# A change to a kernel

A Trainium2 kernel in Tile for eight cores. Each change is traced through the code before it is run; then its result is given, and at the end why.

## The inputs

From the reference program:

~~~python
D_MODEL = 1024
BATCH = 1
SEQ = 256
DEPTH = 2
GRID_W = 64
CTX_LEN = 256
BLOCK_Q = 128
RET_CHUNK = 128
ROPE_THETA = 10000.0
EPS = 1e-6
RET_HEADS = 8
RET_HEAD_DIM = 64
GQA_HEADS = 8
GQA_KV_HEADS = 2
GQA_HEAD_DIM = 64
GQA_GROUP = GQA_HEADS // GQA_KV_HEADS
MLA_HEADS = 8
MLA_Q_RANK = 384
MLA_KV_RANK = 256
MLA_NOPE = 64
MLA_ROPE = 32
MLA_V = 64
FFN_DIM = 2816
N_EXPERTS = 8
TOP_K = 2
EXPERT_DIM = 3584
RET_W = RET_HEADS * RET_HEAD_DIM
GQA_QW = GQA_HEADS * GQA_HEAD_DIM
GQA_KW = GQA_KV_HEADS * GQA_HEAD_DIM
L0_WIDTHS = (RET_W, RET_W, RET_W, RET_W, GQA_QW, GQA_KW, GQA_KW)
L0_IN = sum(L0_WIDTHS)
L0_SPLITS = tuple(int(v) for v in np.cumsum(L0_WIDTHS)[:-1])
L1_WIDTHS = (MLA_Q_RANK, MLA_KV_RANK, MLA_ROPE)
L1_IN = sum(L1_WIDTHS)
L1_SPLITS = tuple(int(v) for v in np.cumsum(L1_WIDTHS)[:-1])
kernel_name = "hybrid_retention_gqa_mla_moe_dit"
~~~

The reference program's inputs, by name, type and shape, before any split over the cores:

~~~text
x: bfloat16 [1, 256, 1024]
c: bfloat16 [1, 1024]
ctx: bfloat16 [1, 256, 1024]
c_ctx: bfloat16 [1024]
l0_ada_w: bfloat16 [1024, 6144]
l0_ada_b: bfloat16 [6144]
l0_norm1_g: bfloat16 [1024]
l0_norm2_g: bfloat16 [1024]
l0_w_in: bfloat16 [1024, 2816]
l0_ret_log_decay: bfloat16 [2, 8]
l0_q_norm_g: bfloat16 [64]
l0_k_norm_g: bfloat16 [64]
l0_w_out: bfloat16 [1024, 1024]
l0_ffn_w1: bfloat16 [1024, 2816]
l0_ffn_w3: bfloat16 [1024, 2816]
l0_ffn_w2: bfloat16 [2816, 1024]
l1_ada_w: bfloat16 [1024, 6144]
l1_ada_b: bfloat16 [6144]
l1_norm1_g: bfloat16 [1024]
l1_norm2_g: bfloat16 [1024]
l1_w_in: bfloat16 [1024, 672]
l1_q_lora_g: bfloat16 [384]
l1_kv_lora_g: bfloat16 [256]
l1_w_uq: bfloat16 [384, 768]
l1_w_ukv: bfloat16 [256, 1024]
l1_q_nope_g: bfloat16 [64]
l1_q_rope_g: bfloat16 [32]
l1_k_nope_g: bfloat16 [64]
l1_k_rope_g: bfloat16 [32]
l1_w_out: bfloat16 [512, 1024]
l1_router: bfloat16 [1024, 8]
l1_exp_w1: bfloat16 [8, 1024, 3584]
l1_exp_w3: bfloat16 [8, 1024, 3584]
l1_exp_w2: bfloat16 [8, 3584, 1024]
~~~

## The kernel

This version passes the check below. Parts that the changes do not touch are left out, as marked.

~~~python
import numpy as np
import concourse.bass as bass
from concourse import mybir
BF = mybir.dt.bfloat16
F32 = mybir.dt.float32
ACT = mybir.ActivationFunctionType
ALU = mybir.AluOpType
AX = mybir.AxisListType
GROUPS = [list(range(8))]
EPS = 1e-6
NE = 8
AXES = ("core_a", "core_b", "hbm")
DBG = None
def input_shard_spec():
    a = AXES
    return {
        "x": (None, a, None),
        "ctx": (None, a, None),
        "c": (None, a),
        "c_ctx": (a,),
        "l0_ada_w": (a, None),
        "l1_ada_w": (a, None),
# ... lines 23 to 29 left out
def rope_tables(rot_dim):
    n = 256
    row = np.repeat(np.arange(4), 64).astype(np.float32)
    col = np.tile(np.arange(64), 4).astype(np.float32)
    ad = rot_dim // 2
    inv = (10000.0 ** (-np.arange(0, ad, 2, dtype=np.float32) / ad)).astype(np.float32)
    ang = np.concatenate([row[:, None] * inv, col[:, None] * inv], axis=-1)
    return (np.repeat(np.cos(ang), 2, axis=1).astype(np.float32),
            np.repeat(np.sin(ang), 2, axis=1).astype(np.float32))
def kernel(tc, ins, outs):
    nc = tc.nc
    V, S, G, T, SP = nc.vector, nc.scalar, nc.gpsimd, nc.tensor, nc.sync
# ... lines 42 to 47 left out
    ENG = [mybir.EngineType.PE, mybir.EngineType.Activation, mybir.EngineType.DVE]
    pid = SP.partition_id()
    with tc.sbuf_pool(name="sb", bufs=1) as P, \
         tc.psum_pool(name="ps", bufs=1) as PS, \
         tc.manual_schedule(engines={mybir.EngineType.SP}):
        END = {"cc": 0, "xtok": 0, "vst": 0, "lgst": 0, "ada0": 1, "ada1": 1, "wqk": 1, "wtk": 1, "lg": 1, "grow": 1, "tcb": 1, "tsb": 1,
# ... lines 54 to 62 left out
        CAP = 207 * 1024
        st = [0]
        placed = []
        ESTART = [3, 3, 3, 4, 5, 6, 7.1, 7.2]
        ESLOT = [0, 1, 2, 3, 4, 5, 0, 1]
        EBYTES = 7168 + 7168 + 8192
        for e in range(NE):
            placed.append((CAP - EBYTES * (ESLOT[e] + 1), EBYTES, ESTART[e], 7 + 0.1 * e))
        def sb(shape, dt, name, end=None):
            n = 2 if dt == BF else 4
            for x in shape[1:]:
                n *= x
            n = (n + 31) // 32 * 32
            a, b = st[0], END.get(name, 8) if end is None else end
            busy = sorted((o, m) for o, m, c, d in placed if c <= b and a <= d)
            if b <= 2:
                off = CAP - n
                for o, m in sorted(busy, key=lambda t: -(t[0] + t[1])):
                    if o < off + n and off < o + m:
                        off = o - n
                off = off // 32 * 32
            else:
                off = 0
                for o, m in busy:
                    if o < off + n and off < o + m:
                        off = o + m
            if not (0 <= off and off + n <= CAP): print("FAIL", name, n, a, b, [x for x in sorted(placed) if x[2] <= b and a <= x[3]])
            assert 0 <= off and off + n <= CAP, (name, off, n)
            placed.append((off, n, a, b))
            return P.tile(shape, dt, name=name, tag=name, offset=off)
        nt_ = [0]
        def tmp(shape, dt, name):
            nt_[0] += 1
            return sb(shape, dt, f"{name}_{nt_[0]}", end=st[0])
        bcount = [0]
        brange = [0, 8]
        def bank(dt=F32, at=None, n=1):
            if at is None:
                at = brange[0] + bcount[0] % (brange[1] - brange[0])
                bcount[0] += 1
            return PS.tile([128, n * (512 if dt == F32 else 1024)], dt, name=f"bank{at}", tag=f"bank{at}_{n}", offset=2048 * at)
        def dbg(name, ap):
            if DBG is not None:
                d = nc.dram_tensor("dbg_" + name, list(ap.shape), ap.dtype)
                nc.gpsimd.dma_start(out=d[:], in_=ap)
                DBG.append("dbg_" + name)
        def after(tile_elem, src_elem, eng=None):
            (eng or G).tensor_copy(tile_elem, src_elem)
        cc = sb([128, 2], BF, "cc")
        SP.dma_start(out=cc[:, 0:1], in_=ins["c"][0].unsqueeze(1))
        S.dma_start(out=cc[:, 1:2], in_=ins["c_ctx"][:].unsqueeze(1))
        ada0 = sb([128, 6144], BF, "ada0")
        SP.dma_start(out=ada0[:, 0:2048], in_=ins["l0_ada_w"][:, 0:2048])
        xtok = sb([64, 1024], BF, "xtok")
        SP.dma_start(out=xtok[0:32, :], in_=ins["x"][0])
        SP.dma_start(out=xtok[32:64, :], in_=ins["ctx"][0])
        lg = sb([128, 2], BF, "lg")
        for i in range(2):
            SP.dma_start(out=lg[:, i:i + 1],
                         in_=ins["l0_ret_log_decay"][i:i + 1, bass.ds(pid, 1)].broadcast_to([128, 1]))
        vst = sb([128, 128], BF, "vst")
        SP.dma_start(out=vst[0:48, :], in_=ins["l0_ada_b"].rearrange("(a p) -> a p", p=128))
        SP.dma_start(out=vst[48:96, :], in_=ins["l1_ada_b"].rearrange("(a p) -> a p", p=128))
# ... lines 126 to 128 left out
        SP.dma_start(out=lgst[0:3, :], in_=ins["l1_q_lora_g"].rearrange("(a p) -> a p", p=128))
        SP.dma_start(out=lgst[3:5, :], in_=ins["l1_kv_lora_g"].rearrange("(a p) -> a p", p=128))
# ... lines 131 to 139 left out
        def head_loads(dep):
# ... lines 141 to 145 left out
            SP.dma_start(out=wtk[:, :, 128:192], in_=win[:, :, bass.ds(pid * 64 + 2048, 64)])
            SP.dma_start(out=wtk[:, :, 192:256], in_=win[:, :, bass.ds(kvg * 64 + 2560, 64)])
            SP.dma_start(out=wtk[:, :, 256:320], in_=win[:, :, bass.ds(kvg * 64 + 2688, 64)])
            SP.dma_start(out=wtk[:, :, 0:64], in_=win[:, :, bass.ds(pid * 64 + 1024, 64)])
            SP.dma_start(out=wtk[:, :, 64:128], in_=win[:, :, bass.ds(pid * 64 + 1536, 64)])
            o = 0
            for k, n in (("l0_q_norm_g", 64), ("l0_k_norm_g", 64), ("l1_q_nope_g", 64), ("l1_k_nope_g", 64),
                         ("l1_q_rope_g", 32), ("l1_k_rope_g", 32)):
                SP.dma_start(out=grow[:, o:o + n], in_=ins[k][:].unsqueeze(0).broadcast_to([128, n]))
                goff[k] = o
                o += n
            SP.dma_start(out=tcb[:], in_=cosb[:].rearrange("(t p) n -> p t n", p=128))
            SP.dma_start(out=tsb[:], in_=sinb[:].rearrange("(t p) n -> p t n", p=128))
        idf = sb([128, 128], F32, "idf")
        G.memset(idf[:], 1.0)
        G.affine_select(out=idf[:], in_=idf[:], pattern=[[-1, 128]], compare_op=ALU.is_equal, fill=0.0,
                        base=0, channel_multiplier=1)
        ident = sb([128, 128], BF, "ident")
        V.tensor_copy(ident[:], idf[:])
        one1 = sb([128, 128], BF, "one1")
        V.memset(one1[:], 1.0)
        zer = sb([128, 512], BF, "zer")
        V.memset(zer[:], 0.0)
        triU = sb([128, 128], BF, "triU")
        G.affine_select(out=triU[:], in_=one1[:], pattern=[[1, 128]], compare_op=ALU.is_gt, fill=0.0, base=0, channel_multiplier=-1)
        triE = sb([8, 3, 8], BF, "triE")
        G.affine_select(out=triE[:, 0:2, :], in_=one1[0:8, 0:16].rearrange("p (a e) -> p a e", a=2), pattern=[[0, 2], [1, 8]],
                        compare_op=ALU.is_gt, fill=0.0, base=0, channel_multiplier=-1)
        G.affine_select(out=triE[:, 2, :], in_=one1[0:8, 0:8], pattern=[[1, 8]],
                        compare_op=ALU.is_equal, fill=0.0, base=0, channel_multiplier=-1)
        iot = sb([128, 512], mybir.dt.float16, "iot")
        G.iota(iot[:], pattern=[[1, 512]], base=1, channel_multiplier=0, allow_small_or_imprecise_dtypes=True)
        onesd = sb([128, 128], BF, "onesd")
        V.memset(onesd[:], 1.0 / 1024)
        I32 = mybir.dt.int32
        def rsqrt(dst, src):
            shp = list(src.shape)
            yi = tmp(shp, I32, "yi")
            V.tensor_scalar(yi[:], src.bitcast(I32), -0.5, float(0x5f375a86), op0=ALU.mult, op1=ALU.add)
            y = yi[:].bitcast(F32)
            t = tmp(shp, F32, "yt")
            for i in range(2):
                V.tensor_tensor(out=t[:], in0=y, in1=y, op=ALU.mult)
                V.scalar_tensor_tensor(t[:], t[:], -0.5, src, op0=ALU.mult, op1=ALU.mult)
                V.scalar_tensor_tensor(dst if i == 1 else y, t[:], 1.5, y, op0=ALU.add, op1=ALU.mult)
        ccf = sb([128, 2], F32, "ccf")
        V.tensor_copy(ccf[:], cc[:])
        cth = sb([128, 2], F32, "cth")
        S.activation(cth[:], ccf[:], ACT.Tanh, scale=0.5)
        ch = sb([128, 2], F32, "ch")
        V.tensor_scalar(ch[:], ccf[:], 0.5, None, op0=ALU.mult)
        scf = sb([128, 2], F32, "scf")
        V.scalar_tensor_tensor(scf[:], cth[:], 1.0, ch[:], op0=ALU.add, op1=ALU.mult)
        sc = sb([128, 2, 2], BF, "sc")
        V.tensor_copy(sc[:, 0, :], scf[:])
        V.tensor_tensor(out=sc[:, 1, :], in0=scf[:], in1=sc[:, 0, :], op=ALU.subtract)
        pv = bank(BF)
        T.transpose(pv[:, 0:128], vst[:], ident[:])
        vt = sb([128, 128], F32, "vt")
        V.tensor_copy(vt[:], pv[:, 0:128])
        pl = bank(BF)
        T.transpose(pl[:, 0:5], lgst[:], ident[0:5, 0:5])
        lgn = sb([128, 5], F32, "lgn")
        V.tensor_copy(lgn[:], pl[:, 0:5])
        def ada_part(rhs, psum, w, j0, j1):
            for j in range(j0, j1):
                T.matmul(psum[:, 4 * (j - j0):4 * (j - j0) + 4], lhsT=w[:, j * 128:(j + 1) * 128],
                         rhs=rhs[:].rearrange("p z t -> p (z t)"), start=True, stop=True)
        def allgather(dst, src, pattern):
            with tc.collective(replica_groups=GROUPS, shared_outs=[dst], sems=1) as cc_:
                (recv,) = cc_.sems
                n = cc_.remote_dma_broadcast_einops(dst, src, remote_sem=recv, repeat=pattern)
                cc_.wait_inc(recv, n, acquire=[dst])
        def alltoall(dst, src, pattern):
            with tc.collective(replica_groups=GROUPS, shared_outs=[dst], sems=1) as cc_:
                (recv,) = cc_.sems
                n = cc_.remote_dma_broadcast_einops(dst, src, remote_sem=recv, rearrange=pattern)
                cc_.wait_inc(recv, n, acquire=[dst])
        def warm_pe(n, src, at):
            wz = tmp([128, 128], BF, "wz")
            G.memset(wz[:], 0.0)
            after(wz[0:1, 0:1], src)
            pb = bank(at=at)
            for _ in range(n):
                T.matmul(pb[:], lhsT=wz[:], rhs=zer[:], start=True, stop=True)
        mod = [sb([128, 48, 2], F32, "mod0"), sb([128, 48, 2], F32, "mod1")]
        W = {}
        def weight_loads(dep):
# ... lines 234 to 255 left out
        def ada_exchange(parts, tag, rhs, fin=True):
# ... lines 257 to 268 left out
            if tag == "a":
                head_loads(pa[0:1, 0:1])
            allgather(pg[:], pa[:], "R p f -> S p R f")
            def finish():
                sm = sb([128, ncol], F32, "sm" + tag)
                V.tensor_reduce(sm[:], pg[:].rearrange("p r f -> p f r"), axis=AX.X, op=ALU.add)
                off = 0
                for (l, w, j0, j1) in parts:
                    n = j1 - j0
                    V.tensor_tensor(out=mod[l][:, j0:j1, :], in0=sm[:, off:off + 2 * n].rearrange("p (j t) -> p j t", t=2),
                                    in1=vt[:, 48 * l + j0:48 * l + j1].unsqueeze(2).broadcast_to([128, n, 2]), op=ALU.add)
                    off += 2 * n
            if not fin:
# ... lines 282 to 285 left out
        def mk_gain(l, i):
            j = 8 + 24 * i
            V.scalar_tensor_tensor(gsc[l][i][:], mod[l][:, j:j + 8, :], 1.0,
                                   vt[:, 96 + 16 * l + 8 * i:104 + 16 * l + 8 * i].unsqueeze(2).broadcast_to([128, 8, 2]),
                                   op0=ALU.add, op1=ALU.mult)
        mk_gain(0, 0)
        px = bank(BF)
        for k in range(8):
            T.transpose(px[:, k * 64:(k + 1) * 64], xtok[:, k * 128:(k + 1) * 128], ident[0:64, 0:64])
        xT = sb([128, 8, 64], F32, "xT")
        V.tensor_copy(xT[:], px[:, 0:512].rearrange("p (k t) -> p k t", t=64))
        def split(hi, lo, src):
            S.copy(hi, src)
            V.tensor_tensor(out=lo, in0=src, in1=hi, op=ALU.subtract)
        def norm_mod(dst, src, l, i, nt, tg, gain_first=True, pm=None):
            if pm is None:
                sq = tmp([128, 8, nt], BF, "sq" + tg)
                S.activation(sq[:], src, ACT.Square)
                pm = bank()
                for k in range(8):
                    T.matmul(pm[:, 0:nt], lhsT=onesd[:], rhs=sq[:, k, :], start=(k == 0), stop=(k == 7))
            ms = tmp([128, nt], F32, "ms" + tg)
            V.tensor_scalar(ms[:], pm[:, 0:nt], EPS, None, op0=ALU.add)
            r = tmp([128, nt], F32, "r" + tg)
            rsqrt(r[:], ms[:])
            xg = tmp([128, 8, nt], F32, "xg" + tg)
            s0 = mod[l][:, 24 * i:24 * i + 8, :]
            g0 = gsc[l][i][:]
            if nt == 64:
                v4 = lambda a: a.rearrange("p k (a t) -> p k a t", a=2)
                bc = lambda a: a.unsqueeze(3).broadcast_to([128, 8, 2, 32])
            else:
                v4 = lambda a: a
                bc = lambda a: a[:, :, 0:1].broadcast_to([128, 8, 32])
            rb = r[:].unsqueeze(1).broadcast_to([128, 8, nt])
            if gain_first:
                G.tensor_tensor(out=v4(xg[:]), in0=v4(src), in1=bc(g0), op=ALU.mult)
                V.tensor_tensor(out=xg[:], in0=xg[:], in1=rb, op=ALU.mult)
            else:
                V.tensor_tensor(out=xg[:], in0=src, in1=rb, op=ALU.mult)
                V.tensor_tensor(out=v4(xg[:]), in0=v4(xg[:]), in1=bc(g0), op=ALU.mult)
            V.tensor_tensor(out=v4(dst), in0=v4(xg[:]), in1=bc(s0), op=ALU.add)
        def residual(dst, psum, prev, gate, nt, sq, pm, k0, k1, kb=0):
            d, p, g = dst[:, k0:k1, :], psum[:, nt * (k0 - kb):nt * (k1 - kb)], gate[:, k0:k1]
            if nt == 64:
                V.tensor_tensor(out=d.rearrange("p k (a t) -> p k a t", a=2), in0=p.rearrange("p (k a t) -> p k a t", a=2, t=32), in1=g, op=ALU.mult)
            else:
                V.tensor_tensor(out=d, in0=p.rearrange("p (k t) -> p k t", t=nt), in1=g, op=ALU.mult)
            V.tensor_tensor(out=d, in0=d, in1=prev[:, k0:k1, :], op=ALU.add)
            S.activation(sq[:, k0:k1, :], d, ACT.Square)
            if pm is not None:
                for k in range(k0, k1):
                    T.matmul(pm[:, 0:nt], lhsT=onesd[:], rhs=sq[:, k, :], start=(k == 0), stop=(k == 7))
        hf = sb([128, 8, 64], F32, "hf")
        h1 = sb([128, 2, 8, 64], BF, "h1")
# ... lines 341 to 345 left out
        hA = sb([128, 2, 8, 2, 8, 32], BF, "hA")
        with tc.collective(replica_groups=GROUPS, shared_outs=[hA[:]], sems=4) as cc_:
            for a in range(2):
                for z in range(2):
                    n = cc_.remote_dma_broadcast_einops(hA[:, z, :, a], h1[:, z, :, 32 * a:32 * a + 32], remote_sem=cc_.sems[2 * z + a],
                                                        repeat="R p k t -> S p k R t")
            after(ada0[0:1, 2048:2049], h1[0:1, 1, 7, 63:64])
            SP.dma_start(out=ada0[:, 2048:6144], in_=ins["l0_ada_w"][:, 2048:6144])
            after(ada1[0:1, 0:1], h1[0:1, 1, 7, 63:64])
            SP.dma_start(out=ada1[:], in_=ins["l1_ada_w"][:])
            for a in range(2):
                for z in range(2):
                    cc_.wait_inc(cc_.sems[2 * z + a], n, acquire=[hA[:, z, :, a]])
        st[0] = 1
        sc2 = sb([128, 2, 2], BF, "sc2", end=1)
        def late_ada(dep):
            after(sc2[0:1, 0, 0:1], dep, V)
            V.tensor_copy(sc2[:], sc[:])
            return ada_exchange([(0, ada0, 16, 48)], "b", [sc2], fin=False)
# ... lines 365 to 384 left out
        V.tensor_tensor(out=dA[:], in0=dA[:], in1=t2[:], op=ALU.add)
# ... lines 386 to 388 left out
        V.tensor_tensor(out=dB[:], in0=t1[:], in1=t2[:], op=ALU.add)
# ... lines 390 to 401 left out
        def tok_lhs(hall, z, k, i):
            return hall[:, z, k].rearrange("p a r t -> p (a r t)")[:, 128 * i:128 * i + 128]
        ZK = [(z, k) for z in range(2) for k in range(8)]
# ... lines 405 to 417 left out
        def scale_rows(i0, i1):
            c = slice(2 * i0, 2 * i1)
            V.tensor_scalar(qs[:, c], qs[:, c], EPS, None, op0=ALU.add)
            rsqrt(qr[:, c], qs[:, c])
            V.tensor_tensor(out=aqk[:, i0:i1], in0=rp[:, i0:i1],
                            in1=qr[:, c].rearrange("p (i z) -> p i z", z=2).unsqueeze(3).broadcast_to([128, i1 - i0, 2, 64]), op=ALU.mult)
            for i in range(i0, i1):
                T.transpose(pq[:, i * 128:(i + 1) * 128], aqk[:, i].rearrange("p z d -> p (z d)"), idf[:])
            t = slice(128 * i0, 128 * i1)
            V.tensor_copy(aqT[:, t], pq[0:64, t])
            S.copy(akT[:, t], pq[64:128, t])
# ... lines 429 to 499 left out
        def gscore(i, at):
            lo, hi = lohi(i)
            w = 128 * (hi - lo)
            pS = bank(at=at)
            T.matmul(pS[:, 0:w], lhsT=aqT[:, 128 * i:128 * i + 128], rhs=akT[:, 128 * lo:128 * hi], start=True, stop=True)
            V.tensor_reduce(nms[:, i:i + 1], pS[:, 0:w], axis=AX.X, op=ALU.max, negate=True)
            S.activation(prob[:, i, 0:w], pS[:, 0:w], ACT.Exp, bias=nms[:, i:i + 1], accum_out=sums[:, i:i + 1])
        def rscore_c(m, at):
            pB = bank(at=at)
            T.matmul(pB[:], lhsT=rkT[:, 256 + 128 * m:384 + 128 * m], rhs=rqT[:], start=True, stop=True)
            V.tensor_tensor(out=sdc[:, m, 0:256], in0=pB[:, 0:256], in1=dB[:, m, :], op=ALU.mult)
            V.tensor_tensor(out=sdc[:, m, 256:512], in0=pB[:, 256:512], in1=dA[:, m, :], op=ALU.mult)
# ... lines 512 to 551 left out
            on = sb([128, 4, 64], F32, "on")
# ... lines 553 to 572 left out
        EW = []
        def load_expert(dep):
            e = len(EW)
            o = CAP - EBYTES * (ESLOT[e] + 1)
            w1 = P.tile([128, 8, 448], BF, name=f"ew1_{e}", tag=f"ew1_{e}", offset=o)
            w3 = P.tile([128, 8, 448], BF, name=f"ew3_{e}", tag=f"ew3_{e}", offset=o + 7168)
            w2 = P.tile([128, 4, 1024], BF, name=f"ew2_{e}", tag=f"ew2_{e}", offset=o + 14336)
            EW.append((w1, w3, w2))
            if dep is not None:
                after(w1[0:1, 0, 0:1], dep)
            SP.dma_start(out=w1[:], in_=ins["l1_exp_w1"][e].rearrange("(k p) n -> p k n", p=128))
            SP.dma_start(out=w3[:], in_=ins["l1_exp_w3"][e].rearrange("(k p) n -> p k n", p=128))
            SP.dma_start(out=w2[:, 0:3, :], in_=ins["l1_exp_w2"][e][0:384, :].rearrange("(k p) n -> p k n", p=128))
            SP.dma_start(out=w2[:, 3, :], in_=ins["l1_exp_w2"][e][320:448, :])
        st[0] = 2
        def gate_bc(l, j, nt):
            g = mod[l][:, 8 * j:8 * j + 8, :]
            if nt == 64:
                return g.unsqueeze(3).broadcast_to([128, 8, 2, 32])
            return g[:, :, 0:1].broadcast_to([128, 8, 32])
# ... lines 593 to 599 left out
        G.tensor_tensor(out=s2f[:, 1], in0=mod[0][:, 24:32, :], in1=s2f[:, 0], op=ALU.subtract)
        ps2 = bank(at=3)
        FT = ((0, 128), (128, 128), (256, 96))
# ... lines 603 to 661 left out
        with tc.collective(replica_groups=GROUPS, shared_outs=[h[:] for hh in hB for h in hh] + [rB[:]], sems=5) as cc_:
# ... lines 663 to 668 left out
            for u in range(2):
                for z in range(2):
                    cc_.wait_inc(cc_.sems[2 * u + z], n, acquire=[hB[u][z][:]])
            cc_.wait_inc(cc_.sems[4], n, acquire=[rB[:]])
        st[0] = 3
        for _ in range(3):
# ... lines 675 to 707 left out
        with tc.collective(replica_groups=GROUPS, shared_outs=[f[:] for f in fr], sems=4) as cc_:
            for p in range(4):
# ... lines 710 to 717 left out
                if p > 0:
                    cc_.wait_inc(cc_.sems[p - 1], n, acquire=[fr[p - 1][:]])
            cc_.wait_inc(cc_.sems[3], n, acquire=[fr[3][:]])
        sq2 = sb([128, 8, 64], BF, "sq2", end=4)
        xg2 = sb([128, 8, 64], F32, "xgl", end=4)
# ... lines 723 to 725 left out
        def piece_sum(p):
            pz = bank(at=p)
            for r in range(8):
                for z in range(2):
                    T.matmul(pz[:, 0:128], lhsT=ident[:], rhs=fr[p][:, r, z].rearrange("p k t -> p (k t)"),
                             start=(r == 0 and z == 0), stop=(r == 7 and z == 1))
            k = slice(2 * p, 2 * p + 2)
            gb = gsc[1][0][:, k, :].unsqueeze(3).broadcast_to([128, 2, 2, 32])
            residual(x2, pz, x1, gate_bc(0, 5, 64), 64, sq2, None, 2 * p, 2 * p + 2, 2 * p)
            V.tensor_tensor(out=v4(xg2[:, k]), in0=v4(x2[:, k]), in1=gb, op=ALU.mult)
            split(h3[:, 0, k, :], h3[:, 1, k, :], xg2[:, k])
        def piece_front(p):
            for k in (2 * p, 2 * p + 1):
                for z in range(2):
                    T.matmul(pl1[0:64, 0:384], lhsT=h3[:, z, k, :], rhs=wi1[:, k, 0:384], start=(k == 0 and z == 0), stop=(k == 7 and z == 1))
                    T.matmul(pl2[0:64, 0:288], lhsT=h3[:, z, k, :], rhs=wi1[:, k, 384:672], start=(k == 0 and z == 0), stop=(k == 7 and z == 1))
        with tc.manual_schedule(engines={mybir.EngineType.SP, mybir.EngineType.PE}):
            piece_sum(0)
            for p in range(1, 4):
# ... lines 745 to 747 left out
            for k in range(8):
                T.matmul(pm3[0:64, 0:1], lhsT=sq2[:, k, :], rhs=onesd[:, 0:1], start=(k == 0), stop=(k == 7))
            piece_front(3)
        ms3 = sb([64, 1], F32, "ms3", end=4)
# ... lines 752 to 759 left out
        SP.dma_start(out=wo1[:], in_=ins["l1_w_out"].rearrange("(r p) n -> p r n", p=128))
        with tc.manual_schedule(engines={mybir.EngineType.SP, mybir.EngineType.PE, mybir.EngineType.DVE, mybir.EngineType.Activation}):
            u3 = sb([64, 672], F32, "u3", end=4)
            V.scalar_tensor_tensor(u3[:, 0:384], pl1[0:64, 0:384], r3[:], sWb[:, 0:384], op0=ALU.mult, op1=ALU.add)
# ... lines 764 to 767 left out
            after(s4b[0:1, 0, 0:1], r3[0:1, 0:1])
            G.tensor_copy(s4b[:], mod[1][:, 24:32, 0:1].broadcast_to([128, 8, 32]))
            psr = bank(at=3)
            for k in range(8):
                T.matmul(psr[0:32, 0:8], lhsT=s4b[:, k, :], rhs=rtf[:, k, :], start=(k == 0), stop=(k == 7))
            ps4 = [bank(at=h) for h in range(2)]
            for k in range(8):
                T.transpose(ps4[k // 4][0:32, 128 * (k % 4):128 * (k % 4) + 128], s4b[:, k, :], idf[:])
            lss = sb([64, 3], F32, "lss")
            junk = sb([64, 384], BF, "junk")
# ... lines 778 to 801 left out
            for k in range(6):
                T.transpose(pt6[:, 64 * k:64 * k + 64], lat[:, 128 * k:128 * k + 128], idf[0:64, 0:64])
            latf = sb([128, 6, 64], F32, "latf")
            lq = sb([128, 2, 3, 32], BF, "lq", end=5)
            lkv = sb([128, 2, 2, 64], BF, "lkv", end=5)
            lkr = sb([96, 2, 64], BF, "lkr", end=5)
            gl = lambda k0, k1, n: lgn[:, k0:k1].unsqueeze(2).broadcast_to([128, k1 - k0, n])
            p3v = lambda k0, k1: pt6[:, 64 * k0:64 * k1].rearrange("p (k t) -> p k t", t=64)
            V.tensor_tensor(out=latf[:, 3:5, :], in0=p3v(3, 5), in1=gl(3, 5, 64), op=ALU.mult)
# ... lines 811 to 817 left out
            for h in range(2):
                S.copy(s4r[:, 512 * h:512 * h + 512], ps4[h][0:32, :])
        lA = sb([128, 2, 2, 2, 8, 32], BF, "lA")
        lQ = sb([128, 2, 3, 8, 32], BF, "lQ", end=5)
        lK = sb([96, 2, 2, 8, 32], BF, "lK", end=5)
        with tc.collective(replica_groups=GROUPS, shared_outs=[lA[:], lQ[:], lK[:]], sems=4) as cc_:
            for z in range(2):
                n = cc_.remote_dma_broadcast_einops(lA[:, z], lkv[:, z].rearrange("p k (a t) -> p k a t", a=2), remote_sem=cc_.sems[z],
                                                    repeat="R p k a t -> S p k a R t")
            n = cc_.remote_dma_broadcast_einops(lQ[:].rearrange("p z k r t -> p (z k) r t"), lq[:].rearrange("p z k t -> p (z k) t"),
                                                remote_sem=cc_.sems[2], repeat="R p k t -> S p k R t")
            n = cc_.remote_dma_broadcast_einops(lK[64:96].rearrange("p z a r t -> p (z a) r t"),
                                                lkr[64:96].rearrange("p z (a t) -> p (z a) t", a=2),
                                                remote_sem=cc_.sems[3], repeat="R p k t -> S p k R t")
            for z in range(2):
                cc_.wait_inc(cc_.sems[z], n, acquire=[lA[:, z]])
            cc_.wait_inc(cc_.sems[2], n, acquire=[lQ[:]])
            cc_.wait_inc(cc_.sems[3], n, acquire=[lK[64:96]])
        st[0] = 5
        load_expert(lA[0:1, 0, 0, 0, 0, 0:1])
# ... lines 838 to 853 left out
        V.tensor_copy(qro[:], pq1[:, 0:192].rearrange("p (i d) -> p i d", d=96)[:, :, 64:96])
        S.copy(nq[:, 2:6, :], pkv[:].rearrange("p (i d) -> p i d", d=128)[:, :, 0:64])
        mv1 = sb([128, 4, 64], BF, "mv1")
        S.copy(mv1[:], pkv[:].rearrange("p (i d) -> p i d", d=128)[:, :, 64:128])
        warm_pe(19, nq[0:1, 0, 0:1], 5)
        nsq = sb([128, 6, 64], F32, "nsq")
        V.tensor_tensor(out=nsq[:], in0=nq[:], in1=nq[:], op=ALU.mult)
        rsq = sb([128, 2, 32], F32, "rsq")
        V.tensor_tensor(out=rsq[:], in0=qro[:], in1=qro[:], op=ALU.mult)
# ... lines 863 to 873 left out
        gr = growf[:, goff["l1_q_rope_g"]:goff["l1_q_rope_g"] + 32]
        V.tensor_scalar(gN[:, 0:2, :], gq.unsqueeze(1).broadcast_to([128, 2, 64]), sc96, None, op0=ALU.mult)
        V.tensor_copy(gN[:, 2:6, :], gk.unsqueeze(1).broadcast_to([128, 4, 64]))
        qC = sb([128, 2, 32], F32, "qC")
        qS = sb([128, 2, 32], F32, "qS")
        grb = gr.unsqueeze(1).broadcast_to([128, 2, 32])
        V.scalar_tensor_tensor(qC[:], tmm[:, :, 0:32], sc96, grb, op0=ALU.mult, op1=ALU.mult)
        V.scalar_tensor_tensor(qS[:], tmm[:, :, 32:64], sc96, grb, op0=ALU.mult, op1=ALU.mult)
        V.tensor_tensor(out=nq[:], in0=nq[:], in1=nr[:, 0:6].unsqueeze(2).broadcast_to([128, 6, 64]), op=ALU.mult)
        qcat = sb([128, 2, 96], F32, "qcat")
        kn = sb([128, 4, 64], F32, "kn")
        V.tensor_tensor(out=qcat[:, :, 0:64], in0=nq[:, 0:2, :], in1=gN[:, 0:2, :], op=ALU.mult)
        V.tensor_tensor(out=kn[:], in0=nq[:, 2:6, :], in1=gN[:, 2:6, :], op=ALU.mult)
        V.tensor_tensor(out=qro[:], in0=qro[:], in1=nr[:, 6:8].unsqueeze(2).broadcast_to([128, 2, 32]), op=ALU.mult)
        qrs = sb([128, 2, 32], F32, "qrs")
        V.tensor_tensor(out=qrs[:], in0=qro[:], in1=qS[:], op=ALU.mult)
        V.tensor_tensor(out=qro[:], in0=qro[:], in1=qC[:], op=ALU.mult)
        e2 = lambda a, e: a.rearrange("p i (d e) -> p i d e", e=2)[:, :, :, e]
        V.tensor_tensor(out=e2(qcat[:, :, 64:96], 0), in0=e2(qro[:], 0), in1=e2(qrs[:], 1), op=ALU.subtract)
        V.tensor_tensor(out=e2(qcat[:, :, 64:96], 1), in0=e2(qro[:], 1), in1=e2(qrs[:], 0), op=ALU.add)
        pqt = bank()
        for i in range(2):
            T.transpose(pqt[0:96, 128 * i:128 * i + 128], qcat[:, i, :], idf[:])
        pkt = bank()
        for i in range(4):
            T.transpose(pkt[0:64, 128 * i:128 * i + 128], kn[:, i, :], idf[:])
        mqT = sb([96, 256], F32, "mqT")
        V.tensor_copy(mqT[:], pqt[0:96, 0:256])
        mkT = sb([96, 512], F32, "mkT")
        S.copy(mkT[0:64, :], pkt[0:64, 0:512])
        G.tensor_tensor(out=mkT[64:96, :], in0=fl(lK[64:96, 0]), in1=fl(lK[64:96, 1]), op=ALU.add)
        pO1, rs1 = attend(lambda i: mqT[:, 128 * i:128 * i + 128], mkT, mv1, 2, lambda i: (0, 4), "ma", BF)
        mo = sb([128, 2, 2, 64], BF, "mo")
        V.tensor_tensor(out=mo[:], in0=pO1[:, 0:128].rearrange("p (i d) -> p i d", d=64).unsqueeze(2).broadcast_to([128, 2, 2, 64]),
                        in1=rs1[:].unsqueeze(2).unsqueeze(3).broadcast_to([128, 2, 2, 64]), op=ALU.mult)
        pmo = bank(BF)
        for i in range(2):
            T.transpose(pmo[:, 128 * i:128 * i + 128], mo[:, i].rearrange("p u d -> p (u d)"), ident[:])
        moS = sb([128, 8, 32], BF, "moS")
        V.tensor_copy(moS[:], pmo[:, 0:256].rearrange("p (s t) -> p s t", t=32))
        st[0] = 6
        moR = sb([128, 8, 32], BF, "moR")
        alltoall(moR[:], moS[:], "R p S f -> S p R f")
        load_expert(moR[0:1, 0, 0:1])
        x3 = sb([128, 8, 32], F32, "x3")
        sq3 = sb([128, 8, 32], BF, "sq3", end=6)
        xg4 = sb([128, 8, 32], F32, "xg4_", end=6)
        pm4 = bank()
        with tc.manual_schedule(engines={mybir.EngineType.SP, mybir.EngineType.PE, mybir.EngineType.DVE, mybir.EngineType.Activation}):
            mc = sb([128, 4, 32], BF, "mc", end=6)
            for u, cp in ((0, V.tensor_copy), (1, S.copy)):
                cp(mc[64 * u:64 * u + 64], moR[64 * u:64 * u + 64].rearrange("p (m u) t -> p m u t", u=2)[:, :, u])
            for j in range(8):
                if j % 4 == 0:
                    pw1 = bank()
                for r in range(4):
                    T.matmul(pw1[:, 32 * (j % 4):32 * (j % 4) + 32], lhsT=wo1[:, r, 128 * j:128 * j + 128], rhs=mc[:, r, :],
                             start=(r == 0), stop=(r == 3))
                if j % 4 == 3:
                    kk = slice(j - 3, j + 1)
                    residual(x3, pw1, x2[:, :, 0:32], gate_bc(1, 2, 32), 32, sq3, None, j - 3, j + 1, j - 3)
                    V.tensor_tensor(out=xg4[:, kk], in0=x3[:, kk], in1=gsc[1][1][:, kk, 0:1].broadcast_to([128, 4, 32]), op=ALU.mult)
            for k in range(8):
                T.matmul(pm4[0:32, 0:1], lhsT=sq3[:, k, :], rhs=onesd[:, 0:1], start=(k == 0), stop=(k == 7))
            dbg("x3", x3[:])
            ms4 = sb([32, 1], F32, "ms4", end=6)
            V.tensor_scalar(ms4[:], pm4[0:32, 0:1], EPS, None, op0=ALU.add)
# ... lines 941 to 946 left out
            for k in range(8):
                T.transpose(ptk[0:32, 128 * k:128 * k + 128], xg4[:, k, :], idf[:])
            lgt = sb([32, 8], F32, "lgt")
            V.scalar_tensor_tensor(lgt[:], plg[0:32, 0:8], r4[:], sRb[:], op0=ALU.mult, op1=ALU.add)
# ... lines 951 to 977 left out
        gA = sb([128, 2, 2, 8], F32, "gA", end=7.3)
        hT = sb([128, 2, 1024], BF, "hT", end=7)
        with tc.collective(replica_groups=GROUPS, shared_outs=[gA[:], hT[:]], sems=4) as cc_:
            for z in range(2):
                n = cc_.remote_dma_broadcast_einops(gA[:, z].rearrange("p a e -> p (a e)"),
                                                    gm[16 * z:16 * z + 16].rearrange("p a e -> p (a e)"), remote_sem=cc_.sems[z],
                                                    repeat="R p f -> S (R p) f")
            for z in range(2):
                n = cc_.remote_dma_broadcast_einops(hT[:, z, :], hK[16 * z:16 * z + 16, :], remote_sem=cc_.sems[2 + z],
                                                    repeat="R p f -> S (R p) f")
            for z in range(2):
                cc_.wait_inc(cc_.sems[z], n, acquire=[gA[:, z]])
            for z in range(2):
                cc_.wait_inc(cc_.sems[2 + z], n, acquire=[hT[:, z, :]])
        pu = [bank(at=f) for f in range(4)]
        pgy = [bank(at=4, n=2), bank(at=6, n=2)]
        for b_ in pu:
            T.matmul(b_[:], lhsT=zer[:, 0:128], rhs=zer[:], start=True, stop=True)
        for b_ in pgy:
            for h in range(2):
                T.matmul(b_[:, 512 * h:512 * h + 512], lhsT=zer[:, 0:128], rhs=zer[:], start=True, stop=True)
        brange[:] = [4, 8]
        st[0] = 7
        mkb = sb([128, 2, 8], BF, "mkb", end=7)
        V.tensor_copy(mkb[:], gA[:, :, 1, :])
        pps, pps2, pc8, poff = pu
        for z in range(2):
            T.matmul(pc8[0:8, 0:1], lhsT=mkb[:, z, :], rhs=one1[:, 0:1], start=(z == 0), stop=(z == 1))
        cntB = sb([8, 128], BF, "cntB", end=7)
        V.tensor_copy(cntB[:], pc8[0:8, 0:1].broadcast_to([8, 128]))
        T.matmul(pps[:, 0:16], lhsT=triU[:], rhs=mkb[:].rearrange("p z e -> p (z e)"), start=True, stop=False, skip_group_check=True)
        T.matmul(pps[:, 8:16], lhsT=one1[:], rhs=mkb[:, 0, :], start=False, stop=False, skip_group_check=True)
        T.matmul(pps2[:, 0:16], lhsT=triU[:], rhs=mkb[:].rearrange("p z e -> p (z e)"), start=True, stop=False, skip_group_check=True)
        T.matmul(pps2[:, 8:16], lhsT=one1[:], rhs=mkb[:, 0, :], start=False, stop=True, skip_group_check=True)
        T.matmul(pps[:, 0:16], lhsT=cntB[:], rhs=triE[:, 0:2, :].rearrange("p z e -> p (z e)"), start=False, stop=True, skip_group_check=True)
        T.matmul(poff[0:1, 0:16], lhsT=cntB[:, 0:1], rhs=triE[:, 1:3, :].rearrange("p z e -> p (z e)"), start=True, stop=True)
        oi = sb([1, 16], I32, "oi", end=7)
        V.tensor_copy(oi[:, 0:8], poff[0:1, 0:8])
        V.tensor_scalar(oi[:, 8:16], poff[0:1, 8:16], 1.0, None, op0=ALU.max)
        pm1 = sb([128, 2, 8], F32, "pm1", end=7.3)
        V.scalar_tensor_tensor(pm1[:], pps[:, 0:16].rearrange("p (z e) -> p z e", z=2), 1.0, gA[:, :, 1, :], op0=ALU.add, op1=ALU.mult)
        s1 = sb([128, 2], F32, "s1_", end=7.3)
        s2 = sb([128, 2], F32, "s2_", end=7.3)
        V.tensor_reduce(s2[:], pm1[:], axis=AX.X, op=ALU.max)
        V.tensor_reduce(s1[:], pm1[:], axis=AX.X, op=ALU.add)
        V.tensor_tensor(out=s1[:], in0=s1[:], in1=s2[:], op=ALU.subtract)
        rk1 = sb([128, 2, 8], F32, "rk1", end=7)
        V.scalar_tensor_tensor(rk1[:], pps2[:, 0:16].rearrange("p (z e) -> p z e", z=2), 1.0, gA[:, :, 1, :], op0=ALU.add, op1=ALU.mult)
        offs = nc.values_load_multi_w_load_instructions(
            oi[0:1, 0:8], engines=ENG[1:], min_val=0, max_val=512,
            skip_runtime_bounds_check_because="prefix sums of the counts of 512 routed slots")[1]
        cnts = nc.values_load_multi_w_load_instructions(
            oi[0:1, 8:16], engines=ENG, min_val=1, max_val=256,
            skip_runtime_bounds_check_because="an expert takes each of the 256 tokens at most once, clamped to 1")[1]
        xg = []
        Sels = [sb([128, 2, 256], BF, f"Sel{i}", end=7) for i in range(3)]
        def gather(e):
            Sel = Sels[e % 3]
            V.tensor_scalar(Sel[:, 0, :], iot[:, 0:256], rk1[:, 0, e:e + 1], None, op0=ALU.is_equal)
            V.tensor_scalar(Sel[:, 1, :], iot[:, 0:256], rk1[:, 1, e:e + 1], None, op0=ALU.is_equal)
            T.move_shape([T.shape_register(e)], [[(1, cnts[e])]])
            S.move_shape([S.shape_register(e)], [[(1, cnts[e]), (256, 4)]])
            V.move_shape([V.shape_register(e)], [[(1, cnts[e]), (256, 4)]])
            xe = sb([128, 2, 4, 256], BF, f"xg{e}", end=7 + 0.1 * e)
            xg.append(xe)
            for h in range(2):
                pg = pgy[h]
                for k in range(4):
                    for z in range(2):
                        T.matmul(pg[:, 256 * k:256 * k + 256].shape_from_register(T.shape_register(e)),
                                 lhsT=hT[:, z, 512 * h + 128 * k:512 * h + 128 * k + 128],
                                 rhs=Sel[:, z, :].shape_from_register(T.shape_register(e)), start=(z == 0), stop=(z == 1))
                eng = (S, V)[h]
                o_ = xe[:, h].shape_from_register(eng.shape_register(e))
                i_ = pg[:].rearrange("p (k s) -> p k s", k=4).shape_from_register(eng.shape_register(e))
                if h == 0:
                    S.activation(o_, i_, ACT.Copy)
                else:
                    V.tensor_copy(o_, i_)
        SGT = sb([128, 4, 256], BF, "SGT")
        def gate_matrix():
            gg = sb([128, 2, 8], F32, "gg", end=7.3)
            g1 = sb([128, 2], F32, "g1_", end=7.3)
            g2 = sb([128, 2], F32, "g2_", end=7.3)
            V.tensor_tensor(out=gg[:], in0=pm1[:], in1=s2[:].unsqueeze(2).broadcast_to([128, 2, 8]), op=ALU.is_equal)
            V.tensor_tensor(out=gg[:], in0=gg[:], in1=gA[:, :, 0, :], op=ALU.mult)
            V.tensor_reduce(g2[:], gg[:], axis=AX.X, op=ALU.add)
            V.tensor_reduce(g1[:], gA[:, :, 0, :], axis=AX.X, op=ALU.add)
            V.tensor_tensor(out=g1[:], in0=g1[:], in1=g2[:], op=ALU.subtract)
            SG = sb([128, 2, 512], BF, "SG", end=7.3)
            SGb = sb([128, 2, 512], BF, "SGb", end=7.3)
            for z in range(2):
                G.tensor_scalar(SG[:, z, :], iot[:], s1[:, z:z + 1], g1[:, z:z + 1], op0=ALU.is_equal, op1=ALU.mult)
                G.tensor_scalar(SGb[:, z, :], iot[:], s2[:, z:z + 1], g2[:, z:z + 1], op0=ALU.is_equal, op1=ALU.mult)
            G.tensor_tensor(out=SG[:], in0=SG[:], in1=SGb[:], op=ALU.add)
            pst = pu[3][:].bitcast(BF)
            for q in range(4):
                for z in range(2):
                    T.transpose(pst[:, 256 * q + 128 * z:256 * q + 128 * z + 128], SG[:, z, 128 * q:128 * q + 128], ident[:])
            S.copy(SGT[:].rearrange("p q t -> p (q t)"), pst)
        py = pgy
        ys = [sb([128, 4, 768], BF, f"ys{i}") for i in range(2)]
        th = [sb([128, 256], BF, f"eth{i}", end=7.9) for i in range(4)]
        ea = [sb([128, 4, 256], BF, f"ea{i}", end=7.9) for i in range(2)]
        for i in range(2):
            G.memset(ea[i][0:64, 3, :], 0.0)
        def sreg(e):
            return T.shape_register(e)
        def up(e):
            w1, w3, w2 = EW[e]
            for f in range(4):
                c = (0, 128, 256, 320)[f]
                lo = 64 if f == 3 else 0
                for z, w in ((0, w1), (1, w3)):
                    for k in range(8):
                        T.matmul(pu[f][:, 256 * z:256 * z + 256].shape_from_register(sreg(e)), lhsT=w[:, k, c:c + 128],
                                 rhs=xg[e][:, k // 4, k % 4, :].shape_from_register(sreg(e)), start=(k == 0), stop=(k == 7))
                S.activation(th[f][lo:128, :], pu[f][lo:128, 0:256], ACT.Silu)
                V.tensor_tensor(out=ea[e % 2][lo:128, f, :], in0=th[f][lo:128, :], in1=pu[f][lo:128, 256:512], op=ALU.mult)
        def down(e):
            w1, w3, w2 = EW[e]
            for k in range(8):
                c = 256 * (k % 4)
                for f in range(4):
                    T.matmul(py[k // 4][:, c:c + 256].shape_from_register(sreg(e)), lhsT=w2[:, f, 128 * k:128 * k + 128],
                             rhs=ea[e % 2][:, f, :].shape_from_register(sreg(e)), start=(f == 0), stop=(f == 3))
            S.copy(ys[0][:, :, bass.ds(offs[e], 256)], py[0][:].rearrange("p (k s) -> p k s", k=4))
            V.tensor_copy(ys[1][:, :, bass.ds(offs[e], 256)], py[1][:].rearrange("p (k s) -> p k s", k=4))
            st[0] = 7 + 0.1 * (e + 1)
            if len(EW) < NE:
                load_expert(None)
        for e in range(4):
            gather(e)
        up(0)
        for e in range(4, NE):
            gather(e)
        for e in range(1, NE):
            up(e)
            down(e - 1)
            if e == 3:
                gate_matrix()
        down(NE - 1)
        st[0] = 8
        ysT = sb([128, 4, 1024], BF, "ysT")
        for q in range(4):
            pt = bank(BF, at=q)
            for k in range(8):
                T.transpose(pt[:, 128 * k:128 * k + 128], ys[k // 4][:, k % 4, 128 * q:128 * q + 128], ident[:])
            if q % 2 == 0:
                S.copy(ysT[:, q, :], pt[:])
            else:
                V.tensor_copy(ysT[:, q, :], pt[:])
        yo = sb([128, 8, 8, 2, 16], BF, "yo")
        brange[:] = [0, 8]
        for k2 in range(4):
            pt = bank(at=4 + k2)
            for k in (2 * k2, 2 * k2 + 1):
                for q in range(4):
                    T.matmul(pt[:, 256 * (k % 2):256 * (k % 2) + 256], lhsT=ysT[:, q, 128 * k:128 * k + 128], rhs=SGT[:, q, :],
                             start=(q == 0), stop=(q == 3))
                src = pt[:, 256 * (k % 2):256 * (k % 2) + 256].rearrange("p (z s t) -> p s z t", z=2, t=16)
                if k % 2 == 0:
                    S.copy(yo[:, :, k], src)
                else:
                    V.tensor_copy(yo[:, :, k], src)
        yr = sb([128, 8, 8, 32], BF, "yr")
        alltoall(yr[:], yo[:].rearrange("p s k z t -> p s k (z t)"), "R p S k t -> S p R k t")
        pyz = bank()
        for r in range(8):
            T.matmul(pyz[:, 0:256], lhsT=ident[:], rhs=yr[:, r].rearrange("p k t -> p (k t)"), start=(r == 0), stop=(r == 7))
        xo = sb([128, 8, 32], F32, "xo")
        V.tensor_tensor(out=xo[:], in0=pyz[:, 0:256].rearrange("p (k t) -> p k t", t=32), in1=gate_bc(1, 5, 32), op=ALU.mult)
        xob = sb([128, 8, 32], BF, "xob")
        V.tensor_tensor(out=xob[:], in0=xo[:], in1=x3[:], op=ALU.add)
        pxo = bank(BF)
        for k in range(8):
            T.transpose(pxo[0:32, 128 * k:128 * k + 128], xob[:, k, :], ident[:])
        xot = sb([32, 1024], BF, "xot")
        V.tensor_copy(xot[:], pxo[0:32, :])
        xall = sb([32, 8, 1024], BF, "xall")
        allgather(xall[:], xot[:], "R p f -> S p R f")
        SP.dma_start(out=out.rearrange("(r t) d -> t r d", t=32), in_=xall[:])
~~~

## The check

Each version is built for the chip and then run in the instruction-level simulator with its race detector on. The run must end, and the outputs must be finite and agree with the reference within bounds. A version can fail by a data race, a semaphore race, a deadlock, NaN or inf, wrong values, a read of memory that it has not written, or a refusal by the build. The simulator fills memory that was never written with NaN and refuses most reads of bytes that still belong to an earlier tile. Tile gives a tile its slot at its first write; tiles of one tag take their slots in the order in which the code first writes them, while other ready work may be reordered; a deadlock over slots is found when the kernel is built.

## Change 1, to the kernel above

~~~diff
--- before.py
+++ after.py
@@ -164,7 +164,7 @@
         V.tensor_copy(ident[:], idf[:])
         one1 = sb([128, 128], BF, "one1")
         V.memset(one1[:], 1.0)
-        zer = sb([128, 512], BF, "zer")
+        zer = sb([128, 512], BF, "zer", end=6)
         V.memset(zer[:], 0.0)
         triU = sb([128, 128], BF, "triU")
         G.affine_select(out=triU[:], in_=one1[:], pattern=[[1, 128]], compare_op=ALU.is_gt, fill=0.0, base=0, channel_multiplier=-1)
@@ -175,7 +175,7 @@
                         compare_op=ALU.is_equal, fill=0.0, base=0, channel_multiplier=-1)
         iot = sb([128, 512], mybir.dt.float16, "iot")
         G.iota(iot[:], pattern=[[1, 512]], base=1, channel_multiplier=0, allow_small_or_imprecise_dtypes=True)
-        onesd = sb([128, 128], BF, "onesd")
+        onesd = sb([128, 128], BF, "onesd", end=6)
         V.memset(onesd[:], 1.0 / 1024)
         I32 = mybir.dt.int32
         def rsqrt(dst, src):
@@ -915,7 +915,7 @@
         moR = sb([128, 8, 32], BF, "moR")
         alltoall(moR[:], moS[:], "R p S f -> S p R f")
         load_expert(moR[0:1, 0, 0:1])
-        x3 = sb([128, 8, 32], F32, "x3")
+        x3 = sb([128, 8, 32], F32, "x3", end=6)
         sq3 = sb([128, 8, 32], BF, "sq3", end=6)
         xg4 = sb([128, 8, 32], F32, "xg4_", end=6)
         pm4 = bank()
@@ -996,6 +996,15 @@
         for b_ in pgy:
             for h in range(2):
                 T.matmul(b_[:, 512 * h:512 * h + 512], lhsT=zer[:, 0:128], rhs=zer[:], start=True, stop=True)
+        xs = sb([128, 8, 33], F32, "xs", end=6)
+        G.tensor_copy(xs[:, :, 0:32], x3[:])
+        G.tensor_copy(xs[:, :, 32:33], mod[1][:, 40:48, 0:1])
+        x3r = sb([128, 8, 33], F32, "x3r", end=6)
+        alltoall(x3r[:], xs[:], "R p S f -> S p R f")
+        x3z = sb([128, 3, 128], F32, "x3z", end=7.3)
+        for z in range(2):
+            G.tensor_copy(x3z[:, z].rearrange("p (r t) -> p r t", t=16), x3r[:, :, 16 * z:16 * z + 16])
+        G.tensor_copy(x3z[:, 2], x3r[:, 0, 32:33].broadcast_to([128, 128]))
         brange[:] = [4, 8]
         st[0] = 7
         mkb = sb([128, 2, 8], BF, "mkb", end=7)
@@ -1030,9 +1039,9 @@
             oi[0:1, 8:16], engines=ENG, min_val=1, max_val=256,
             skip_runtime_bounds_check_because="an expert takes each of the 256 tokens at most once, clamped to 1")[1]
         xg = []
-        Sels = [sb([128, 2, 256], BF, f"Sel{i}", end=7) for i in range(3)]
+        Sels = [sb([128, 2, 256], BF, f"Sel{i}", end=7) for i in range(2)]
         def gather(e):
-            Sel = Sels[e % 3]
+            Sel = Sels[e % 2]
             V.tensor_scalar(Sel[:, 0, :], iot[:, 0:256], rk1[:, 0, e:e + 1], None, op0=ALU.is_equal)
             V.tensor_scalar(Sel[:, 1, :], iot[:, 0:256], rk1[:, 1, e:e + 1], None, op0=ALU.is_equal)
             T.move_shape([T.shape_register(e)], [[(1, cnts[e])]])
@@ -1055,6 +1064,7 @@
                 else:
                     V.tensor_copy(o_, i_)
         SGT = sb([128, 4, 256], BF, "SGT")
+        x3T = sb([128, 3, 128], F32, "x3T")
         def gate_matrix():
             gg = sb([128, 2, 8], F32, "gg", end=7.3)
             g1 = sb([128, 2], F32, "g1_", end=7.3)
@@ -1075,6 +1085,9 @@
                 for z in range(2):
                     T.transpose(pst[:, 256 * q + 128 * z:256 * q + 128 * z + 128], SG[:, z, 128 * q:128 * q + 128], ident[:])
             S.copy(SGT[:].rearrange("p q t -> p (q t)"), pst)
+            for z in range(3):
+                T.transpose(pu[2][:, 128 * z:128 * z + 128], x3z[:, z], idf[:])
+            V.tensor_copy(x3T[:].rearrange("p z f -> p (z f)"), pu[2][:, 0:384])
         py = pgy
         ys = [sb([128, 4, 768], BF, f"ys{i}") for i in range(2)]
         th = [sb([128, 256], BF, f"eth{i}", end=7.9) for i in range(4)]
@@ -1127,33 +1140,35 @@
                 S.copy(ysT[:, q, :], pt[:])
             else:
                 V.tensor_copy(ysT[:, q, :], pt[:])
-        yo = sb([128, 8, 8, 2, 16], BF, "yo")
-        brange[:] = [0, 8]
-        for k2 in range(4):
-            pt = bank(at=4 + k2)
-            for k in (2 * k2, 2 * k2 + 1):
+        yo = [sb([128, 1024], BF, f"yo{z}") for z in range(2)]
+        yr = [sb([128, 8, 128], BF, f"yr{z}") for z in range(2)]
+        xob = [sb([128, 128], BF, f"xob{z}") for z in range(2)]
+        xall = [sb([128, 8, 128], BF, f"xall{z}") for z in range(2)]
+        xo = sb([128, 2, 128], F32, "xo")
+        for z in range(2):
+            for h in range(2):
+                pt = bank(at=4 + 2 * z + h)
                 for q in range(4):
-                    T.matmul(pt[:, 256 * (k % 2):256 * (k % 2) + 256], lhsT=ysT[:, q, 128 * k:128 * k + 128], rhs=SGT[:, q, :],
+                    T.matmul(pt[:], lhsT=SGT[:, q, 128 * z:128 * z + 128], rhs=ysT[:, q, 512 * h:512 * h + 512],
                              start=(q == 0), stop=(q == 3))
-                src = pt[:, 256 * (k % 2):256 * (k % 2) + 256].rearrange("p (z s t) -> p s z t", z=2, t=16)
-                if k % 2 == 0:
-                    S.copy(yo[:, :, k], src)
+                if h == 0:
+                    S.copy(yo[z][:, 0:512], pt[:])
                 else:
-                    V.tensor_copy(yo[:, :, k], src)
-        yr = sb([128, 8, 8, 32], BF, "yr")
-        alltoall(yr[:], yo[:].rearrange("p s k z t -> p s k (z t)"), "R p S k t -> S p R k t")
-        pyz = bank()
-        for r in range(8):
-            T.matmul(pyz[:, 0:256], lhsT=ident[:], rhs=yr[:, r].rearrange("p k t -> p (k t)"), start=(r == 0), stop=(r == 7))
-        xo = sb([128, 8, 32], F32, "xo")
-        V.tensor_tensor(out=xo[:], in0=pyz[:, 0:256].rearrange("p (k t) -> p k t", t=32), in1=gate_bc(1, 5, 32), op=ALU.mult)
-        xob = sb([128, 8, 32], BF, "xob")
-        V.tensor_tensor(out=xob[:], in0=xo[:], in1=x3[:], op=ALU.add)
-        pxo = bank(BF)
-        for k in range(8):
-            T.transpose(pxo[0:32, 128 * k:128 * k + 128], xob[:, k, :], ident[:])
-        xot = sb([32, 1024], BF, "xot")
-        V.tensor_copy(xot[:], pxo[0:32, :])
-        xall = sb([32, 8, 1024], BF, "xall")
-        allgather(xall[:], xot[:], "R p f -> S p R f")
-        SP.dma_start(out=out.rearrange("(r t) d -> t r d", t=32), in_=xall[:])
+                    V.tensor_copy(yo[z][:, 512:1024], pt[:])
+        with tc.collective(replica_groups=GROUPS, shared_outs=[t_[:] for t_ in yr + xall], sems=4) as cc_:
+            for z in range(2):
+                n = cc_.remote_dma_broadcast_einops(yr[z][:], yo[z][:].rearrange("p (s f) -> p s f", s=8), remote_sem=cc_.sems[z],
+                                                    rearrange="R p S f -> S p R f")
+            for z in range(2):
+                cc_.wait_inc(cc_.sems[z], n, acquire=[yr[z][:]])
+                pyz = bank(at=z)
+                for r in range(8):
+                    T.matmul(pyz[:, 0:128], lhsT=ident[:], rhs=yr[z][:, r, :], start=(r == 0), stop=(r == 7))
+                V.tensor_tensor(out=xo[:, z], in0=pyz[:, 0:128], in1=x3T[:, 2], op=ALU.mult)
+                V.tensor_tensor(out=xob[z][:], in0=xo[:, z], in1=x3T[:, z], op=ALU.add)
+                n2 = cc_.remote_dma_broadcast_einops(xall[z][:], xob[z][:], remote_sem=cc_.sems[2 + z], repeat="R p f -> S p R f")
+            for z in range(2):
+                cc_.wait_inc(cc_.sems[2 + z], n2, acquire=[xall[z][:]])
+        ov = out.rearrange("(r z p) d -> z r p d", z=2, p=16)
+        for z in range(2):
+            SP.dma_start(out=ov[z], in_=xall[z][:].rearrange("(r p) c f -> r p (c f)", p=16))
~~~

### Trace

1. The hunks, in order.
- `zer`, `onesd` and `x3` get `end=6`, so their bytes may be reused by tiles made from `st[0]` 7.
- New at `st[0] = 6`: `xs` [128,8,33] F32, `x3r` of the same shape, an `alltoall` with one semaphore, and `x3z` [128,3,128] F32 with `end=7.3`.
- `Sels` shrinks from 3 to 2, and `gather` uses `e % 2`.
- `x3T` [128,3,128] F32 is added. `gate_matrix` transposes `x3z` through `pu[2]` (bank 2, columns 0:384).
- The tail is rewritten: `yo`, `yr`, `xob` and `xall` become pairs, `xo` is [128,2,128], banks 4 to 7 and 0 to 1 are used, one collective has four semaphores, and there are two output DMAs.

2. Does anything printed use the shortened tiles after 6? The last read of `zer` is the loop over `pgy`, before `st[0] = 7`. The last printed read of `onesd` is the `pm4` matmul at 6. The old late read of `x3`, `in1=x3[:]`, is removed, and the remaining one is `G.tensor_copy(xs[:, :, 0:32], x3[:])` at 6. Lines 951 to 977 are left out, but they also stand before `st[0] = 7`. A tile placed later on those bytes waits for these readers through Tile's tracking. Closed by the position of these reads.

3. Space. `xs` and `x3r` take 8*33*4 = 1056 bytes each, and `x3z` and `x3T` take 1536 each. At 7 the growth is 1536 + 1536 = 3072, against savings of 1024 (`x3`), 1024 (`zer`), 256 (`onesd`) and 1024 (one `Sel`), which is 3328. The net is 256 bytes less. At 6 the growth is 3648 bytes; the total cannot be formed from the printed lines. At 8 the pairs total 4096 + 4096 + 512 + 4096 + 1024 = 13824 bytes, against 28160 before.

4. Values of the exchange. Pattern `"R p S f -> S p R f"` gives core s `x3r[p, R, f] = xs_R[p, s, f]`: feature 128s+p for the 32 tokens of core R. Column 32 holds `mod[1][:, 40 + s, 0]`, the gate that `gate_bc(1, 5, 32)` gave before. Both parts of `xs` are written by GpSimd from SBUF, which it may read. All 33 columns are written before the send.

5. Token order. `x3z[:, z]` puts token 32r+16z+t at column 16r+t. `gA` places row `gm[16 * z + p]` of core R at partition 16R+p by `"R p f -> S (R p) f"`, which is the same order. `x3r[:, 0, 32:33].broadcast_to([128, 128])` is the gate, constant over columns, so its transpose is the gate along the free dimension on every partition. Consistent.

6. Is `x3z` alive in `gate_matrix`? It is called at e = 3 after `down(2)`, which sets `st[0] = 7 + 0.1 * 3`, the 7.3 that `gg` and `SG` also use. New tiles there see `c <= b and a <= d` with d = 7.3, so `x3z` is not overlapped.

7. Bank 2. The transposes write 384 fp32 columns, within 512. `up(3)` has written `pu[2]` and its readers are earlier; `up(4)` starts each group with `start=(k == 0)`. Does the lost written state break an accumulation? The group of z = 0 finishes its eight k before z = 1 begins, and no group is open across `gate_matrix`. Columns beyond an expert's count may now hold finite `x3` or gate values; they reach `th` and `ea`, but `down` reads only the register's count. The bank is shared between TensorE, ScalarE and VectorE on one tile, so Tile orders the accesses.

8. Two `Sel` slots. `gather(2)` rewrites `Sels[0]` after the matmuls of `gather(0)`. It is the same tile, so the write-after-read is tracked; only overlap is lost.

9. Combine. For z, h: `pt[:]` is [128 tokens, 512 features] = `SGT[:, q, 128z:128z+128]` transposed times `ysT[:, q, 512h:...]`, summed over q 0..3. K is the slot in both. One bank each: 4, 5, 6, 7. These held `pgy`, whose last readers are the `ys` copies that feed `ysT`. ScalarE fills columns 0:512 of `yo[z]` and VectorE 512:1024, each from its own bank.

10. Final collective. z = 0: `yr[0][p, R, f]` is core R's partial for feature 128s+f. Eight identity matmuls sum it in bank 0, then VectorE multiplies by `x3T[:, 2]` and adds `x3T[:, 0]`. Only one input of the multiply is PSUM, which the Trainium skill's PSUM page requires. `xob[0]` then goes out on `sems[2]`. z = 1 uses bank 1 and `sems[1]`, `sems[3]`. Can one wait take another's increments? Each of the four transfers has its own semaphore, so no. Can it block? All `yr` sends precede every wait, and of this collective's arrivals the data of the `xall` send of z needs only `yr[z]`. No cycle is seen.

11. PSUM tags: banks 0 and 1 were BF tiles `pt` at `at=q`; their readers are the `ysT` copies, which precede the combine. The removed `brange[:] = [0, 8]` matters to no remaining call, since every later `bank` has `at`.

12. Output. `ov[z]` maps row 32r+16z+p, matching partition 16r+p, and `(c f)` is feature 128c+f. The destination is fully covered by two disjoint halves, each waited by `cc_.wait_inc(cc_.sems[2 + z], ...)`.

13. Suspicion: the source `rearrange("(r p) c f -> r p (c f)", p=16)` has a second dimension that steps whole partitions. The Trainium skill's DMA page warns that an SBUF-side pattern with a non-leading partition step builds and runs but mis-addresses on the chip. Here, however, r steps 16 rows and p one row with count 16, so both are one uniform walk of 128 rows, unlike the page's transposed `p k f` example. If the source side is folded to [row, 128] it is legal; by flat indexing it also reads the right rows. If the three dimensions stay as written and the simulator follows the chip, p = 1 reads past the row into other tiles. No printed line settles which, so this stays open.

14. Weighing. Mapping, liveness, banks and semaphores all hold, and no certain fault was found. The riskiest new access is the output DMA of step 13; only its order in memory, 16r+p as one ascending partition run, speaks for it, while the warning speaks against it. The data path up to it closes with `cc_.wait_inc(cc_.sems[2 + z], n2, acquire=[xall[z][:]])`. The forecast is a pass, with a real remainder for a read outside `xall` there.

Verdict before the run: it passes the check (chance of passing: 66 in 100).

### Result

The version read memory that it had not written, or went out of bounds.

~~~text
concourse.bass_interp.WorkerFailure: Worker process crashed during simulation: 1 (exit code 1), 2 (exit code 1), 3 (exit code 1), 4 (exit code 1), 5 (exit code 1), 6 (exit code 1), 7 (exit code 1), 8 (exit code 1)
Worker 1 raised ValueError: xall0_3242: access pattern [[16384, 8], [1, 16384]] at element offset 0, with 2-byte elements, spans bytes [0, 32768) of each partition, counted from the tensor's first byte there, but the tensor's bytes there are [0, 2048). On trn2 a run past the end does not wrap into the next partition: it lands on whatever is allocated after the tensor in the same one. Keep the access inside the tensor, or allocate one tensor that covers the whole range
(The other workers' errors are in this exception's `raised`, and on stderr.)
~~~

## Trying a fix

Step 13 left this open. In `[[16384, 8], [1, 16384]]`, `r` alone is the partition dimension, and `p` is folded into a run of 16 * 1024 elements: 32768 bytes against the 2048 of `xall0`. Each source needs one partition dimension, so one DMA per `r`.

~~~diff
--- before.py
+++ after.py
@@ -1172,3 +1172,4 @@
         ov = out.rearrange("(r z p) d -> z r p d", z=2, p=16)
         for z in range(2):
-            SP.dma_start(out=ov[z], in_=xall[z][:].rearrange("(r p) c f -> r p (c f)", p=16))
+            for r in range(8):
+                SP.dma_start(out=ov[z][r], in_=xall[z][16 * r:16 * r + 16].rearrange("p c f -> p (c f)"))
~~~

Each source is now 16 partitions of 1024 contiguous elements, 2048 bytes, inside `xall0` or `xall1`. Row p of piece r goes to output row 32r+16z+p, so the sixteen DMAs cover all 256 rows once, and no tile grows. The remaining risk is a second fault in the new exchange or in the values, hidden by the crash; steps 4 to 11 speak against one. A pass is likely. Chance of passing: 85 in 100.

The patched version passed the check.

The pass confirms that sixteen sources, each with one partition dimension, stay inside their tiles, that the output rows and values are right, and that the crash hid no second fault that the check can see; the patched version was not run on a chip. The patch cures the fault. It keeps the exchange in two halves; what it gives up is one output DMA per half, now eight DMAs of 16 partitions each.

## Why change 1 failed

The rule that decides this is on the Trainium skill's SBUF and DMA pages: the partitions of an SBUF operand come from dim 0 alone, and any later step runs on inside the same partition.

Before the change, `in_=xall[:]` of a [32, 8, 1024] tile kept its 32 partitions as dim 0, and only the DRAM side was rearranged.

A chip would be harmed: by the DMA page such a DMA builds and runs on trn2 but reads other bytes. Only `p` = 0 of each 16 would be right, so 240 of 256 output rows would be wrong (not run).

The trace in hindsight. Step 13 found the place, cited the right warning and even wrote the failure ("p = 1 reads past the row into other tiles"), then left it open. It excused the pattern as "one uniform walk of 128 rows", assuming that `r` and `p` might fold into one partition dim. It also set the case apart from the page's `p k f` example, although the page's rule covers any non-leading dim that steps partitions.

The printed string decides it: `"(r p) c f -> r p (c f)"` leaves `p` outside dim 0. The destination gives no help: in `ov[z]`, `r` steps 32 rows and `p` one, so those two do not fold there.

Step 12 has the destination rows and features right, and its "matching partition 16r+p" is true of where the rows lie in `xall`. It is not true of where the rearranged source reads them, since the chip does not index flat. The patched version reads those partitions by slicing `16 * r:16 * r + 16` on dim 0. Step 14 let ascending partitions outweigh the warning. The byte sums of step 3 recount correctly.

To carry over. When a change adds a rearranged SBUF operand, to a DMA or to a compute engine, write out its [step, count] list and check that only dim 0 steps partitions and that the later dims stay within one partition's row, even where the split rows ascend evenly. The DMA page exempts only a destination walked through a DGE shape register.
